# A change to a kernel

A Trainium2 kernel in raw Bass. Each change is traced through the code before it is run; then its result is given, and at the end why.

## The inputs

From the reference program:

~~~python
D_MODEL = 1024
BATCH = 1
SEQ = 256
DEPTH = 2
N_A_LAYERS = DEPTH // 2
N_B_LAYERS = DEPTH - N_A_LAYERS
DN_ALPHA = (2 * DEPTH) ** 0.25
DN_BETA = (8 * DEPTH) ** -0.25
LN_EPS = 1e-5
SSM_EXPAND = 2
SSM_D_INNER = SSM_EXPAND * D_MODEL
SSM_HEAD_DIM = 64
SSM_HEADS = SSM_D_INNER // SSM_HEAD_DIM
SSM_GROUPS = 4
SSM_STATE = 128
SSM_CONV = 4
SSM_CHUNK = 128
SSM_CONV_DIM = SSM_D_INNER + 2 * SSM_GROUPS * SSM_STATE
SSM_IN_DIM = SSM_D_INNER + SSM_CONV_DIM + SSM_HEADS
ATTN_HEAD_DIM = 64
ATTN_GROUPS = ((128, 1, 6), (512, 4, 5), (2048, 16, 5))
ATTN_HEADS = sum(g[2] for g in ATTN_GROUPS)
ATTN_WIDTH = ATTN_HEADS * ATTN_HEAD_DIM
ATTN_BLOCK = 128
N_BUCKETS = 32
MAX_DISTANCE = 2048
MOE_GROUPS = 4
MOE_EXPERTS_PER_GROUP = 8
MOE_TOP_K = 2
MOE_D_FF = 512
kernel_name = 'yoco_ssd_dilated_attn_hmoe'
~~~

The reference program's inputs, by name, type and shape:

~~~text
x: float32 [1, 256, 1024]
ssm_in_w: float32 [1, 1024, 5152]
ssm_conv_w: float32 [1, 4, 3072]
ssm_conv_b: float32 [1, 3072]
ssm_dt_bias: float32 [1, 32]
ssm_a_log: float32 [1, 32]
ssm_d: float32 [1, 32]
ssm_norm_w: float32 [1, 2048]
ssm_out_w: float32 [1, 2048, 1024]
kv_w: float32 [1024, 2048]
attn_q_w: float32 [1, 1024, 1024]
attn_o_w: float32 [1, 1024, 1024]
rel_bias: float32 [32, 16]
moe_group_w: float32 [2, 1024, 4]
moe_group_b: float32 [2, 4]
moe_expert_w: float32 [2, 4, 1024, 8]
moe_expert_b: float32 [2, 4, 8]
moe_gate_w: float32 [2, 4, 8, 1024, 512]
moe_up_w: float32 [2, 4, 8, 1024, 512]
moe_down_w: float32 [2, 4, 8, 512, 1024]
ln_g: float32 [2, 2, 1024]
ln_b: float32 [2, 2, 1024]
~~~

## The kernel

This version passes the check below. Parts that the changes do not touch are left out, as marked.

~~~python
import numpy as np
import concourse.bass as bass
from concourse import mybir
from contextlib import ExitStack
F32 = mybir.dt.float32
F32R = mybir.dt.float32r
ALU = mybir.AluOpType
ACT = mybir.ActivationFunctionType
AX = mybir.AxisListType
P = 128
D = 1024
S = 256
TB = S // P
KD = D // P
DI = 2048
NH = 32
HD = 64
G = 4
HG = NH // G
AH = 16
AGROUPS = ((0, 6), (6, 5), (11, 5))
E = 32
CAP = 64
NBLK = S // CAP
CAND = E * NBLK
NITEM = 44
assert CAND == P and NITEM >= E + (2 * S - E) // CAP + 5
# ... lines 28 to 35 stand in the diff
SCALE = HD ** -0.5
J_IN = 0
J_Z = J_IN + 6
J_OUT = J_Z + 8
J_MOE0 = J_OUT + 8
J_ATT = J_MOE0
J_MOE1 = J_ATT + 16
# ... lines 43 to 59 stand in the diff
            ln_g, ln_b, out):
    ctx = ExitStack()
    with ctx:
        def sem(name):
            return ctx.enter_context(nc.semaphore(name))
        arena_words = 28400
        with nc.sbuf_tensor("two_slots", [P, 2, SLOT], F32):
            with nc.sbuf_tensor("reach_down", [P, 4 * SLOT + C_HT + SLOT], F32) as reach_down:
                pass
        with nc.sbuf_tensor("four_slots", [P, 4, SLOT], F32):
            with nc.sbuf_tensor("reach_gate", [P, 4 * SLOT + C_WORK + SLOT], F32) as reach_gate:
                pass
        with nc.sbuf_tensor("five_slots", [P, 5, SLOT], F32):
            with nc.sbuf_tensor("reach_up", [P, 4 * SLOT + C_WORK + SLOT], F32) as reach_up:
                pass
        with nc.sbuf_tensor("split_ring", [P, RING, SLOT], F32R) as split_ring:
            pass
        ring = ctx.enter_context(nc.sbuf_tensor("ring", [P, RING, SLOT], F32))
        with nc.sbuf_tensor("split_arena", [P, arena_words], F32R) as split_arena:
            pass
        arena = ctx.enter_context(nc.sbuf_tensor("arena", [P, arena_words], F32))
        decay_rows = nc.dram_tensor("decay_rows", (NH, S), F32).ap()
        toeplitz_rows = nc.dram_tensor("toeplitz_rows", (AH, P // 4, 384), F32).ap()
        bank = [ctx.enter_context(nc.psum_tensor(f"bank{i}", [P, 512], F32)) for i in range(8)]
        top = [0]
        def take(n):
            v = arena[:, top[0]:top[0] + n]
            top[0] += n
            assert top[0] <= arena_words
            return v
        cst = take(C_END)
# ... lines 91 to 97 left out
        ident = cst[:, C_ID:C_ID + P]
        tri = cst[:, C_TRI:C_TRI + P]
        stri = cst[:, C_STRI:C_STRI + P]
        ones = cst[:, C_ONE:C_ONE + P]
        iota = cst[:, C_IOTA:C_IOTA + CAP]
# ... lines 103 to 106 left out
        threshold = take(2)
        prior = take(64)
        folded = take(2 * RC)
        lnst = take(64)
# ... lines 111 to 122 left out
        xw = take(512)
# ... lines 124 to 138 left out
        top[0] = work
        sel = take(TB * P).rearrange("p (t c) -> p t c", t=TB)
        selg = take(TB * P).rearrange("p (t c) -> p t c", t=TB)
# ... lines 142 to 151 left out
        ylow_at = top[0]
# ... lines 153 to 160 stand in the diff
        slot_of = take(TB * E).rearrange("p (t e) -> p t e", t=TB)
        slot_pair = take(2 * TB).rearrange("p (a t) -> p a t", a=2)
        assert top[0] <= spare
# ... lines 164 to 171 stand in the diff
        take(TB * D + CAP)
        moe_top = top[0]
        last_lnw = arena[:, lower_at:lower_at + 2 * D].rearrange("p (a d) -> p a d", a=2)
        assert work == C_WORK and hT_at == C_HT and lnw_at == C_HT + SLOT // 2 and moe_top <= arena_words
        selT = split_arena[:, selT_at:selT_at + S]
        y_high = split_arena[:, yhigh_at:yhigh_at + D]
# ... lines 178 to 184 stand in the diff
            return arena[:, at:at + 512]
        def sorted_slots(half):
            tiles = arena[:, (upper_at if half else lower_at):][:, 0:4 * 512]
            return bass.AP(tensor=tiles.tensor, offset=tiles.offset, ap=[list(tiles.ap[0]), [512, 4], [1, 512 + CAP]])
        top[0] = arena_words - 4096
        bias = take(AH * S).rearrange("p (h c) -> p h c", h=AH)
        top[0] = work
# ... lines 192 to 212 left out
        assert top[0] <= arena_words - 4096
        small = ctx.enter_context(nc.sbuf_tensor("small", [P, 2, NITEM + 2], mybir.dt.int32))
# ... lines 215 to 230 stand in the diff
        x_in, c_in, r_in, h_in, b_in = (sem(n) for n in ("x_in", "c_in", "r_in", "h_in", "b_in"))
        ln_in, last_ln_in = sem("ln_in"), sem("last_ln_in")
        dve_c, pool_c = sem("dve_c"), sem("pool_c")
        dt_mm, dt_a, dt_b, dt_c, dt_dve, acs_mm, dt_ready = (sem(n) for n in (
            "dt_mm", "dt_a", "dt_b", "dt_c", "dt_dve", "acs_mm", "dt_ready"))
        x_split = sem("x_split")
        dt_parts = sem("dt_parts")
        w_high, w_low_p, w_low_v = sem("w_high"), sem("w_low_p"), sem("w_low_v")
        ch_mm, ch_seed, ch_conv, ch_silu = sem("ch_mm"), sem("ch_seed"), sem("ch_conv"), sem("ch_silu")
        cb_mm, cb_ready, btok_mm, btok_ready = sem("cb_mm"), sem("cb_ready"), sem("btok_mm"), sem("btok_ready")
        xt_mm, xt_ready = sem("xt_mm"), sem("xt_ready")
# ... lines 242 to 248 left out
        tb_mm, tb_row, tb_out, tb_in = sem("tb_mm"), sem("tb_row"), sem("tb_out"), sem("tb_in")
        var_ready, rstd_ready = sem("var_ready"), sem("rstd_ready")
        mix_mm = sem("mix_mm")
        fold_row, fold_mm = sem("fold_row"), sem("fold_mm")
        warm = sem("warm")
        h_mixed = sem("h_mixed")
        h_ready = sem("h_ready")
        h_final = [sem(f"h_final{t}") for t in range(TB)]
        xn_ready = sem("xn_ready")
        hT_mm = sem("hT_mm")
        hT_a, hT_v = sem("hT_a"), sem("hT_v")
        aT_rest = sem("aT_rest")
        out_done = sem("out_done")
        att = {n: sem("att_" + n) for n in (
# ... lines 263 to 270 stand in the diff
            "slot_gate", "selT", "hid_turned", "hidT", "y_high", "y_low", "comb", "added",
            "end")} for L in range(2)]
        block = ctx.enter_context(nc.Block())
        def in_order(eng, s):
            n = [0]
            def link(ins):
                n[0] += 1
                ins.then_inc(s, 1)
                eng.wait_ge(s, n[0])
# ... lines 280 to 303 left out
        def guesses(eng, L, n):
            return [eng.value_load(first[0:1, L, i:i + 1], min_val=0, max_val=E - 1) for i in range(n)]
# ... lines 306 to 311 stand in the diff
            gain, shift = C_LNG + 2 * L * KD + k, C_LNB + 2 * L * KD + k
            return cst[:, gain:gain + 1], cst[:, shift:shift + 1]
        def two_homes(eng, kind, q):
            away = 4 * SLOT + C_HT if kind == 2 else 4 * SLOT + C_WORK
            at = ((q if kind == 2 else q + 1) & 1) * away
            if not isinstance(q, int):
                at = eng.snap(at, min_val=0, max_val=away)
            return (reach_gate, reach_up, reach_down)[kind][:, bass.ds(at, SLOT)]
        def split_low(eng, unit, i, done):
            eng.wait_ge(w_high, i)
# ... lines 322 to 324 left out
        def _(sp):
            first_slab = pre[0][2]
            sp.dma_start(by_tile(0)[:, 0], first_slab[:, 0]).then_inc(x_in, 16)
            sp.dma_start(hT[:, :, :], xT).then_inc(x_in, 16)
            sp.dma_start(by_tile(0)[:, 1], first_slab[:, 1]).then_inc(w_next, 16)
            def load(j, shape, src, pairs=None):
                if j >= RING:
                    n = j - RING + 1
                    sp.wait_ge(w_used, 2 * n if pairs is None else pairs * 12 + (2 * n + 1))
                sp.dma_start(shape(j), src).then_inc(w_full[j % RING], 16)
# ... lines 335 to 340 stand in the diff
                    here = slice(half * SLOT // 2, (half + 1) * SLOT // 2) if halves else slice(0, SLOT)
                    last_half = half if halves else 1
                    sp.wait_ge(w_used, (q + before) * 12 + (2 * (base - RING) + 4 * kind + 2 * last_half + e + 1))
                    fetch(L, expert, kind, ring[:, j % RING, here], w_second[j % RING] if half else w_full[j % RING], here)
            def ahead(L, base, before, q, kind, expert):
# ... lines 346 to 348 left out
                sp.wait_ge(w_full[j % RING], (q + before) * 16 + 16 * (j // RING))
# ... lines 350 to 360 left out
            def load_moe(L, base, before, guess):
                slots = sorted((slab_at(base, kind, e), kind, e) for kind in range(3) for e in range(2))
                for n, (j, kind, e) in enumerate(slots):
                    if L == 1 and n == 2:
                        outside_ring(L, base, before, guess)
                    sp.wait_ge(w_used, before * 12 + 2 * (j - RING + 1))
# ... lines 367 to 371 left out
                sp.wait_ge(moe[L]["logit"], TB * (L + 1))
                ahead(L, base, before, 1, 2, guess[2])
                sp.wait_ge(moe[L]["route"], L + 1)
                further = further_pairs(sp, L)
                def expert(i):
# ... lines 377 to 384 stand in the diff
                    both = [expert(bass.ds(q * 2 + i, 1)) for i in range(2)]
# ... lines 386 to 397 left out
            for j, shape, src in pre:
                if j == pre[-1][0]:
                    guess = likely_experts(0)
# ... lines 401 to 406 left out
            pairs0 = load_moe(0, J_MOE0, 0, guess)
# ... lines 408 to 420 left out
        def filled(eng, j, pairs=None):
# ... lines 422 to 425 left out
        CH = SLOT // 4
# ... lines 427 to 433 left out
        def low_chunk(eng, unit, done, j, c, pairs=None):
# ... lines 435 to 448 left out
        def _(pe):
# ... lines 450 to 623 left out
            def turn_mixed(L, t, half):
                pe.wait_ge(h_mixed, 2 * TB * L + 2 * t + half + 1)
                for k in range(4 * half, 4 * half + 4):
                    b = bank[t_bank(2 * L) + 2 * t + half]
                    last = nc.tensor.transpose(b[:, (k % 4) * P:(k % 4 + 1) * P], h[:, t, k * P:(k + 1) * P], ident)
                    if L == 0 and t == 0 and k == 0:
                        last.then_inc(w_used, 4)
# ... lines 631 to 638 left out
            last_blocks(0, 1)
# ... lines 640 to 646 stand in the diff
            last_blocks(1, 1)
# ... lines 648 to 655 left out
            def gather(L, half):
# ... lines 657 to 663 left out
                last.then_inc(m["gathered"], 1)
            def sort_tokens(L, tiles):
                m = moe[L]
                pe.wait_ge(m["sorted_sel"], L + 1)
                pe.wait_ge(m["low"], 2 * L + 2)
                for n in tiles:
# ... lines 670 to 672 left out
                    elif n > 2:
# ... lines 674 to 680 stand in the diff
                return 16 * {(0, 0, "first"): 1, (0, 1, "first"): 1, (0, 0, "last"): 2, (0, 1, "last"): 2, (0, 2, "last"): 1,
                             (1, 0, "first"): 2, (1, 1, "first"): 3, (1, 0, "last"): 3, (1, 1, "last"): 4,
                             (1, 2, "last"): 3}[L, kind, which]
            def expert_in(L, base, q, before, kind, out_bank, halves, between=None):
                home = two_homes(pe, kind, q)
                for k in range(KD):
                    if between:
                        between(k)
                    for e in range(2):
# ... lines 690 to 695 stand in the diff
                        last = mm(bank[out_bank][64 * e:64 * e + 64, :], exT[:, k, 64 * e:64 * e + 64], w,
                                  start=k == 0, stop=k == KD - 1)
                        if k % 4 == 3:
                            last.then_inc(w_used, 1)
            def gate(L, base, q, before, halves=None, between=None):
                def second_rows(k):
                    if between:
                        between(k)
                    if k == KD // 2:
                        pe.wait_ge(moe[L]["exT_v"], q + 1)
                pe.wait_ge(moe[L]["exT_a"], q + 1)
# ... lines 707 to 709 left out
            def expert_pair(L, base, q, before, following, halves=None, sort=False):
# ... lines 711 to 739 left out
                for c in range(2):
                    for k in range(4):
                        for e in range(2):
# ... lines 743 to 747 left out
                            at = (c * 4 + k) * 512
# ... lines 749 to 751 left out
                            if k == 3:
                                last.then_inc(w_used, 1)
# ... lines 754 to 762 left out
                if following:
# ... lines 764 to 782 stand in the diff
                active = rt[:, 380:381]
                mm(bank[5][:, 0:1], stri, active, start=True, stop=True).then_inc(m["place"], 1)
# ... lines 785 to 810 stand in the diff
                further = further_pairs(pe, L)
                one_less = pe.value_load(small[0:1, L, NITEM + 1:NITEM + 2], min_val=4, max_val=NITEM // 2 - 4)
# ... lines 813 to 819 left out
            pairs0 = experts(0, J_MOE0, None)
# ... lines 821 to 823 left out
            def project(u, products=(0, 1, 2)):
                kind, n, j, first, last_use = UNITS[u]
# ... lines 826 to 937 left out
        def _(pool):
            T = nc.gpsimd.tensor_tensor
# ... lines 940 to 942 left out
            for i in range(1, 24):
                if i % 3 != 1:
# ... lines 945 to 953 stand in the diff
# ... lines 954 to 958 left out
                T(xw.rearrange("p (r c) -> p r c", r=HG), xtok[:, g, 0, :].rearrange("p (r c) -> p r c", r=HG),
                  dts[:, 7, 0, heads].unsqueeze(2).to_broadcast([P, HG, HD]), ALU.mult).then_inc(xw_ready, 1)
            state_inputs(0)
            for g in range(G):
# ... lines 963 to 973 left out
                st = stats[:, g * TB:(g + 1) * TB]
# ... lines 975 to 1024 left out
        def _(act):
# ... lines 1026 to 1094 left out
            for i in range(2, 24):
# ... lines 1096 to 1101 left out
                    high_chunk(act, J_Z, i - 17)
# ... lines 1103 to 1108 stand in the diff
                if i == 15:
# ... lines 1110 to 1177 left out
            def copy_exT(L):
                m = moe[L]
                act.wait_ge(m["gathered"], 2 * L + 1)
                for k in range(4):
                    gain, shift = scale_of(L, k)
                    last = A(exT[:, k, :], bank[0][:, k * P:(k + 1) * P], ACT.Identity, scale=gain, bias=shift)
                last.then_inc(m["exT_a"], 1)
            def take_exT(L, base, q, before):
                at = slot_starts(act, L, q + 1)
                consumed(act, base, q, before, 8)
                for e in range(2):
                    last = A(exT[:, 0:4, e * CAP:(e + 1) * CAP], sorted_slots(0)[:, :, bass.ds(at[e], CAP)], ACT.Copy)
                last.then_inc(moe[L]["exT_a"], 1)
# ... lines 1191 to 1231 left out
            def experts(L, base, before):
                m = moe[L]
                act.wait_ge(m["gsub"], L + 1)
                ge = rt[:, 64:72]
                A(ge, ge, ACT.Exp).then_inc(m["gexp"], 1)
                act.wait_ge(m["dsub"], L + 1)
                A(rt[:, 72:74], rt[:, 72:74], ACT.Exp).then_inc(m["dexp"], 1)
# ... lines 1239 to 1246 stand in the diff
                with act.Fori(1, further) as q:
                    expert_pair(L, base, q, before, True)
                expert_pair(L, base, further, before, False)
                return further + 1
# ... lines 1251 to 1254 left out
            pairs0 = experts(0, J_MOE0, None)
# ... lines 1256 to 1320 left out
        def _(dve):
# ... lines 1322 to 1338 left out
            def fold_router(L):
                w = cst[:, C_RW + L * KD * RC:C_RW + (L + 1) * KD * RC].rearrange("p (k c) -> p k c", k=KD)
                shift = cst[:, C_LNB + 2 * L * KD:C_LNB + (2 * L + 1) * KD]
                product = shifted[L]
                link(times(product, w, shift.unsqueeze(2).to_broadcast([P, KD, RC])))
                link(V.tensor_reduce(folded[:, L * RC:(L + 1) * RC], product.rearrange("p k c -> p c k"), AX.X, ALU.add))
            def scale_router(L):
                w = cst[:, C_RW + L * KD * RC:C_RW + (L + 1) * KD * RC].rearrange("p (k c) -> p k c", k=KD)
                gain = cst[:, C_LNG + 2 * L * KD:C_LNG + (2 * L + 1) * KD]
                link(times(w, w, gain.unsqueeze(2).to_broadcast([P, KD, RC])))
                V.tensor_reduce(less_sums[L], w.rearrange("p k c -> p c k"), AX.X, ALU.add).then_inc(fold_row, 1)
# ... lines 1350 to 1355 left out
            def likely_pair(L):
                c = R_RB + L * RC
                score, best = prior[:, 0:E], prior[:, E:E + 8]
                at, same = prior_at, prior_same
                link(V.scalar_tensor_tensor(score.rearrange("p (g e) -> p g e", g=G),
                                            row[:, c:c + G].unsqueeze(2).to_broadcast([P, G, 8]), 16.0,
                                            row[:, c + 8:c + RC].rearrange("p (g e) -> p g e", g=G),
                                            ALU.mult, ALU.add))
                link(V.max(best, score))
                link(V.max_index(idx[:, 16:24], best, score))
                link(V.tensor_copy(at, idx[:, 16:24]))
# ... lines 1367 to 1387 left out
                V.tensor_copy(first[:, L, 0:3], at[:, 0:3]).then_inc(moe[L]["first"], 1)
# ... lines 1389 to 1486 left out
            def column_sums(st, src, t, c):
                at = (t * 2 + c) * 6
# ... lines 1489 to 1493 left out
            def normalise(n, src, st, t):
                if n != 1:
                    dve.wait_ge(hT_mm, 4 * n + 2 * t + 2)
                dve.wait_ge(rstd_ready, G + TB * n + t + 1)
                V.tensor_scalar(h[:, t, :], src[:, t, :], st[:, 24 + 2 * t:25 + 2 * t], st[:, 28 + t:29 + t],
                                ALU.subtract, ALU.mult).then_inc(xn_ready, 1)
            def mix_norm(n, mix, st):
                if n:
                    dve.wait_ge(h_ready, 1)
                for t in range(TB):
                    for c in range(2):
# ... lines 1505 to 1508 left out
                                               ALU.add).then_inc(h_mixed, 1)
# ... lines 1510 to 1517 stand in the diff
                    link(V.scalar_tensor_tensor(h[:, t, :], yacc[:, t, :], lnst[:, 24 + 2 * t:25 + 2 * t],
                                                last_lnw[:, 0, :], ALU.subtract, ALU.mult))
                    dve.wait_ge(rstd_ready, G + TB * 3 + t + 1)
# ... lines 1521 to 1538 left out
            def copy_hT():
# ... lines 1540 to 1547 left out
                for i in (1, 3, 0, 2):
# ... lines 1549 to 1551 left out
                        dve.wait_ge(hT_v, i // 2 + 1)
# ... lines 1553 to 1568 stand in the diff
                for k in range(4, KD):
                    gain, shift = scale_of(L, k)
# ... lines 1571 to 1578 stand in the diff
                                         sorted_slots(1)[:, :, bass.ds(at[e], CAP)])
                last.then_inc(moe[L]["exT_v"], 1)
# ... lines 1581 to 1586 left out
            def sort_selection(L):
                m = moe[L]
                group = before_group.unsqueeze(1).to_broadcast([P, TB, E])
                dve.wait_ge(m["place"], 2 * L + 2)
                link(V.tensor_copy(before_group, bank[4][:, 96:96 + E]))
                link(V.tensor_tensor(slot_of, group, mask, ALU.mult))
                link(V.tensor_tensor(slot_of, slot_of, gt, ALU.add))
                link(V.tensor_reduce(slot_pair[:, 0, :], slot_of, AX.X, ALU.max))
# ... lines 1595 to 1611 stand in the diff
                if sort:
# ... lines 1613 to 1618 left out
                V.tensor_copy(hidT.rearrange("p k c -> p (k c)"), bank[4][:, :]).then_inc(m["hidT"], 1)
# ... lines 1620 to 1634 stand in the diff
                    V.scalar_tensor_tensor(y_low[:, cc], bank[5 + c][:, :], slot_gate[:, 0:1], y_high[:, cc],
# ... lines 1636 to 1673 left out
            gt = r3(300, E)
# ... lines 1675 to 1686 left out
            def group_scores(t):
                link(V.scalar_tensor_tensor(goh[:, t, :], ix[:, t, 0:1].to_broadcast([P, 4]), 1.0, iota[:, 0:4],
                                            ALU.add, ALU.is_equal))
                link(V.tensor_tensor(tmp[:, t, :, :], lg[:, t, 8:RC].rearrange("p (g e) -> p g e", g=G),
                                     goh[:, t, :].unsqueeze(2).to_broadcast([P, G, 8]), ALU.mult))
                link(V.tensor_reduce(sl[:, t, :], tmp[:, t, :, :].rearrange("p g e -> p e g"), AX.X, ALU.add))
# ... lines 1693 to 1703 stand in the diff
                group_scores(1)
                best_experts(1)
                T(dd, etop[:, :, 1:2], etop[:, :, 0:1], ALU.subtract).then_inc(m["dsub"], 1)
                i8 = iota[:, 0:8].unsqueeze(1).to_broadcast([P, TB, 8])
                link(V.scalar_tensor_tensor(oh0, ix[:, :, 0:1].to_broadcast([P, TB, 8]), 1.0, i8, ALU.add, ALU.is_equal))
                link(V.scalar_tensor_tensor(oh1, ix[:, :, 1:2].to_broadcast([P, TB, 8]), 1.0, i8, ALU.add, ALU.is_equal))
# ... lines 1710 to 1716 stand in the diff
                    ins = T(sel[:, :, i * CAP:(i + 1) * CAP], iota.unsqueeze(1).to_broadcast([P, TB, CAP]),
# ... lines 1718 to 1727 stand in the diff
                link(V.tensor_scalar(rr, dd, 1.0, None, ALU.add))
# ... lines 1729 to 1731 left out
                link(T(oh0, oh0, pr[:, :, 0:1].to_broadcast([P, TB, 8]), ALU.mult))
# ... lines 1733 to 1773 stand in the diff
                with dve.Fori(1, further) as q:
                    expert_pair(L, base, q, before, True)
# ... lines 1776 to 1784 stand in the diff
            def projected(u):
                dve.wait_ge(att["proj"], u + 1)
                V.tensor_copy(unit_buffer(u), bank[u % 2][:, 0:512 if UNITS[u][0] == "V" else S]
                              ).then_inc(att["ev_v"], 1)
# ... lines 1789 to 1855 left out
            for i in (0, 2):
                scaled(i)
                scaled(i + 1)
                oT_rest(i)
# ... lines 1860 to 1868 stand in the diff
UNITS = [("K", i, J_ATT, i == 0, i == 3) for i in range(4)]
# ... lines 1870 to 1899 left out
def kernel(**inputs):
# ... lines 1901 to 1905 left out
    lay = lambda w: w.reshape(KD, P, -1).transpose(1, 0, 2).reshape(P, -1)
# ... lines 1907 to 1917 left out
    router = [np.concatenate([a["moe_group_w"][i], np.zeros((D, 4), f),
                              a["moe_expert_w"][i].transpose(1, 0, 2).reshape(D, E)], 1) for i in range(2)]
    consts = np.concatenate([
        a["ssm_conv_w"][0].reshape(4, 24, P).transpose(2, 1, 0).reshape(P, 96),
        a["ssm_conv_b"][0].reshape(24, P).T,
# ... lines 1923 to 1933 stand in the diff
# ... lines 1934 to 1938 left out
    arrays = {
# ... lines 1940 to 1943 left out
# ... lines 1944 to 1950 stand in the diff
    r = run(nc, [{"in_" + n: v for n, v in arrays.items()}], core_ids=[0])
    return r.results[0]["out_0"]
~~~

## The check

Each version is built for the chip and then run in the instruction-level simulator with its race detector on. The run must end, and the outputs must be finite and agree with the reference within bounds. A version can fail by a data race, a semaphore race, a deadlock, NaN or inf, wrong values, a read of memory that it has not written, or a refusal by the build. The simulator fills memory that was never written with NaN and refuses most reads of bytes that still belong to an earlier tile. The race detector takes semaphore waits and drains, with what follows from them, as order. Queue order serves between TensorE's matmuls and transposes, except in the row-tile case below; on another engine it does not order a compute instruction's write after an earlier compute instruction's read, whatever the distance. It also counts as data races, when nothing orders them, two engines on one PSUM bank and 32-partition quadrant, reads included; two matmuls from different row tiles of one tiling mode into one bank and quadrant; and two Pool instructions in which different Q7 cores both read or both write the same 16 partitions, the cores being counted from each operand's start partition. A wait on an engine's compute instruction covers its earlier compute instructions. Most reads of SBUF or PSUM bytes last written under another tensor's name are refused, padding included.

## Change 1, to the kernel above

~~~diff
--- before.py
+++ after.py
@@ -28,8 +28,8 @@
 RING = 6
 SLOT = 4096
 NSPLIT = 3
-C_WORK = 8250
-C_HT = 3939
+C_WORK = 8251
+C_HT = 3940
 WARM = 6
 ALPHA = 4.0 ** 0.25
 EPS = 1e-5
@@ -43,17 +43,18 @@
 PLACE = {J_MOE0: ((0, 2), (1, 3), (4, 5)), J_MOE1: ((2, 1), (3, 4), (0, 5))}
 C_CW, C_CB, C_NW = 0, 96, 120
 C_ID, C_TRI, C_STRI, C_ONE, C_IOTA = 136, 264, 392, 520, 648
-C_RW = C_IOTA + 64
+C_DTW = C_IOTA + 64
+C_RW = C_DTW + KD * NH
 RC = 40
-C_DTW = C_RW + 2 * KD * RC
-C_LNG = C_DTW + KD * NH
+C_LNG = C_RW + 2 * KD * RC
 C_LNB = C_LNG + 4 * KD
 C_EXP = C_LNB + 4 * KD
 C_THR = C_EXP + 1
 C_K = C_THR + 1
 C_SUM4 = C_K + 1
 C_BLK = C_SUM4 + NH
-C_END = C_BLK + 8
+C_NEXT = C_BLK + 8
+C_END = C_NEXT + 1
 R_DTB, R_AL, R_DS, R_RB = 0, 32, 64, 96
 R_END = R_RB + 2 * RC
 def program(nc, x, xT, consts, rows, in_w, out_w, kv_w, q_w, o_w, bias_pack, gate_w, up_w, down_w,
@@ -153,8 +154,8 @@
         take(D)
         upper_at = top[0]
         take(TB * D)
-        rank_item = take(TB * NITEM).rearrange("p (t i) -> p t i", t=TB)
-        gate_item = take(TB * NITEM).rearrange("p (t i) -> p t i", t=TB)
+        product_at = top[0]
+        take(2 * TB * NITEM)
         counts = take(P)
         before_group = take(NH)
         place_of = take(2)
@@ -164,8 +165,9 @@
         yacc = h
         top[0] = spare + 2 * SLOT
         routing_at = top[0]
-        tables = take(2 * TB * CAND).rearrange("p (a t c) -> p a t c", a=2, t=TB)
-        tablesT = take(2 * TB * P)
+        tables = take(2 * TB * (CAND + 1)).rearrange("p (a t c) -> p a t c", a=2, t=TB)
+        first_half_at = top[0]
+        take(2 * S)
         is_item = take(NITEM)
         rt = take(480)
         lower_at = top[0]
@@ -178,7 +180,7 @@
         y_low = split_arena[:, ylow_at:ylow_at + D]
         h_high = split_arena[:, upper_at:upper_at + TB * D].rearrange("p (t d) -> p t d", t=TB)
         h_low = split_arena[:, yhigh_at:yhigh_at + TB * D].rearrange("p (t d) -> p t d", t=TB)
-        sorted_sel = split_arena[:, routing_at:routing_at + TB * 2 * S].rearrange("p (t c) -> p t c", t=TB)
+        sorted_sel = [split_arena[:, at:at + 2 * S] for at in (first_half_at, C_DTW)]
         slot_numbers = hid
         def sorted_tile(k):
             at = lower_at + k * 512 if k < 4 else upper_at + (k - 4) * 512
@@ -215,16 +217,18 @@
         idx = ctx.enter_context(nc.sbuf_tensor("idx", [P, 32], mybir.dt.uint32))
         first = ctx.enter_context(nc.sbuf_tensor("first", [P, 2, 4], mybir.dt.int32))
         starts = ctx.enter_context(nc.sbuf_tensor("starts", [P, 2, NITEM], mybir.dt.int32))
+        columns = ctx.enter_context(nc.sbuf_tensor("columns", [P, 2, NITEM], mybir.dt.int32))
         decays = [arena[:, hT_at:hT_at + KD * S], dec_flat]
         def dec_view(g):
             return decays[g % 2].rearrange("p (r c i) -> p r c i", r=HG, c=TB)
         acs_rows = sq[0:NH, 0:S]
         shifted = [a.rearrange("p (k c) -> p k c", k=KD)
-                   for a in (xw[:, 0:KD * RC], arena[:, routing_at:routing_at + KD * RC])]
+                   for a in (xw[:, 0:KD * RC], arena[:, product_at:product_at + KD * RC])]
         bp = dec_flat[0:32, 0:384 * 2 + AH]
         trow = dec_flat[0:AH, 1024:1024 + 384]
         w_full = [sem(f"w_full{i}") for i in range(RING)]
         w_second = {i: sem(f"w_second{i}") for i in (0, 1, 3)}
+        w_ahead = sem("w_ahead")
         piece_low = sem("piece_low")
         w_used = sem("w_used")
         w_next = sem("w_next")
@@ -263,8 +267,7 @@
             "proj", "ev_a", "ev_v", "score", "negmax", "prob", "pt", "ptc", "pv", "oc",
             "den", "root", "lse", "wexp", "o", "oT", "oTa", "oTl")}
         routing = {n: sem("route_" + n) for n in (
-            "first", "logit", "gsub", "gexp", "dsub", "dexp", "mask", "rank", "active", "place", "table", "turned",
-            "turnedc", "item", "listed", "ranked", "route", "sel", "gathered",
+            "first", "logit", "gsub", "gexp", "dsub", "dexp", "mask", "rank", "active", "place", "item", "listed", "route", "sel", "gathered",
             "high", "low", "sorted_sel", "sorted", "stored_a", "stored_v")}
         moe = [routing | {n: sem(f"moe{L}_" + n) for n in (
             "exT_a", "exT_v", "silu", "hid", "slot_sel", "slot_turned",
@@ -306,6 +309,8 @@
         def slot_starts(eng, L, q):
             return [eng.value_load(starts[0:1, L, bass.ds(q * 2 + e, 1)], min_val=0, max_val=2 * S - 1)
                     for e in range(2)]
+        def table_columns(eng, L, q):
+            return [eng.value_load(columns[0:1, L, bass.ds(q * 2 + e, 1)], min_val=0, max_val=CAND) for e in range(2)]
         def slab_at(base, kind, e):
             return base + PLACE[base][kind][e]
         def scale_of(L, k):
@@ -335,6 +340,17 @@
             def fetch(L, expert, kind, home, done, here=slice(0, SLOT)):
                 w = (gate_w, up_w, down_w)[kind]
                 sp.dma_start(home, w[L, bass.ds(expert, 1), :, here].rearrange("e p x -> p (e x)")).then_inc(done, 16)
+            def first_halves(L, base, before, kind, second, next_first):
+                j, ahead_j = slab_at(base, kind, 1), slab_at(base, kind, 0)
+                other = two_homes(sp, kind, 2)
+                for half in range(2):
+                    here = slice(half * SLOT // 2, (half + 1) * SLOT // 2)
+                    sp.wait_ge(w_used, before * 12 + (12 + 2 * (base - RING) + 4 * kind + 2 * half + 2))
+                    fetch(L, second, kind, ring[:, j % RING, here], w_second[j % RING] if half else w_full[j % RING], here)
+                    if half:
+                        sp.wait_ge(w_full[ahead_j % RING], before * 16 + (32 + 16 * (ahead_j // RING)))
+                    fetch(L, next_first, kind, other[:, here],
+                          w_full[ahead_j % RING] if half else w_ahead, here)
             def slab_of_pair(L, base, before, q, kind, e, expert, halves=False):
                 j = slab_at(base, kind, e)
                 for half in range(2 if halves else 1):
@@ -377,8 +393,10 @@
                     return sp.value_load(small[0:1, L, i], min_val=0, max_val=E - 1)
                 def rest_of_pair(q, second, next_first=None, edge=None):
                     for kind in range(3):
-                        slab_of_pair(L, base, before, q, kind, 1, second,
-                                     halves=edge == ("last" if kind == 2 else "first"))
+                        if edge == "first" and kind < 2:
+                            first_halves(L, base, before, kind, second, next_first)
+                            continue
+                        slab_of_pair(L, base, before, q, kind, 1, second)
                         if next_first is not None:
                             ahead(L, base, before, q + 1, kind, next_first)
                 def whole_pair(q, edge=None):
@@ -640,7 +658,7 @@
             last_blocks(1, 0)
             def keep_clock(n, b):
                 for i in range(n):
-                    last = mm(bank[b][:, :], ident, cst[:, C_RW:C_RW + 512], start=True, stop=True)
+                    last = mm(bank[b][:, :], ident, cst[:, C_ID:C_ID + 512], start=True, stop=True)
                     if i == 0:
                         first = last
                 return first
@@ -674,7 +692,7 @@
                         pe.wait_ge(m["stored_v"] if n % 2 == 0 else m["stored_a"], 4 * L + (n - 1) // 2)
                     for t in range(TB):
                         for part in (h_high, h_low):
-                            last = mm(bank[n % 3][:, :], part[:, t, k * P:(k + 1) * P], sorted_sel[:, t, :],
+                            last = mm(bank[n % 3][:, :], part[:, t, k * P:(k + 1) * P], sorted_sel[t],
                                       start=t == 0 and part is h_high, stop=t == TB - 1 and part is h_low)
                     last.then_inc(m["sorted"], 1)
             def second_half(L, kind, which):
@@ -690,6 +708,8 @@
                         j = slab_at(base, kind, e)
                         if k == 0:
                             filled(pe, j, q if before is None else before + q)
+                            if kind == 0 and not e and not isinstance(q, int):
+                                pe.wait_ge(w_ahead, 32 * (L + 1))
                         if k == KD // 2 and halves and e:
                             pe.wait_ge(w_second[j % RING], second_half(L, kind, halves))
                         w = wide(j)[:, k, :] if e else home[:, k * 512:(k + 1) * 512]
@@ -764,19 +784,19 @@
                     up(L, base, q + 1, before, halves)
             def experts(L, base, before):
                 m = moe[L]
-                keep_clock(3, 6)
+                keep_clock(5, 6)
                 pe.wait_ge(m["mask"], L + 1)
                 mask = rt[:, 0:TB * E].rearrange("p (t e) -> p t e", t=TB)
                 b = bank[4]
                 mm(b[:, 0:E], stri, mask[:, 0, :], start=True, stop=True)
                 mm(b[:, E:2 * E], stri, mask[:, 1, :], start=True, stop=False)
-                mm(b[:, E:2 * E], ones, mask[:, 0, :], start=False, stop=True)
+                mm(b[:, E:2 * E], ones, mask[:, 0, :], start=False, stop=True).then_inc(m["rank"], 1)
                 for i in range(NBLK):
                     for t in range(TB):
-                        last = mm(b[i * E:(i + 1) * E, 2 * E:2 * E + 1], mask[:, t, :], ones[:, 0:1],
+                        last = mm(bank[6][i * E:(i + 1) * E, 0:1], mask[:, t, :], ones[:, 0:1],
                                   start=t == 0, stop=t == TB - 1)
                 last.then_inc(m["rank"], 1)
-                keep_clock(1, 6)
+                keep_clock(1, 7)
                 pe.wait_ge(xn_ready, 4 * L + TB)
                 gather(L, 0)
                 pe.wait_ge(m["active"], 2 * L + 1)
@@ -785,26 +805,15 @@
                 pe.wait_ge(m["active"], 2 * L + 2)
                 mm(bank[4][:, 96:96 + E], counts, stri[:, 0:E], start=True, stop=True).then_inc(m["place"], 1)
                 gather(L, 1)
-                pe.wait_ge(m["table"], L + 1)
-                for a in range(2):
-                    for t in range(TB):
-                        c = (a * TB + t) * P
-                        last = nc.tensor.transpose(bank[6][:, c:c + P], tables[:, a, t, :], ident)
-                last.then_inc(m["turned"], 1)
                 def lists(k):
                     if k == 2:
                         pe.wait_ge(m["item"], 2 * L + 1)
                         mm(bank[5][0:1, 64:64 + NITEM], cst[:, C_EXP:C_EXP + 1], is_item, start=True, stop=True)
                         mm(bank[5][0:1, 128:128 + NITEM], ones[:, 0:1], is_item, start=True, stop=True)
+                        mm(bank[5][0:1, 256:256 + NITEM], cst[:, C_NEXT:C_NEXT + 1], is_item, start=True, stop=True)
                         pe.wait_ge(m["item"], 2 * L + 2)
                         mm(bank[5][0:1, 192:192 + NITEM], place_of[:, 1:2], is_item, start=True,
                            stop=True).then_inc(m["listed"], 1)
-                    if k == 4:
-                        pe.wait_ge(m["turnedc"], L + 1)
-                        for i in range(2 * TB):
-                            last = mm(bank[7][:, i * NITEM:(i + 1) * NITEM], tablesT[:, i * P:(i + 1) * P], is_item,
-                                      start=True, stop=True)
-                        last.then_inc(m["ranked"], 1)
                 gate(L, base, 0, before, between=lists)
                 up(L, base, 0, before)
                 pe.wait_ge(m["route"], L + 1)
@@ -945,9 +954,6 @@
                     split_low(pool, nc.gpsimd, i, w_low_p)
                 if i >= 20:
                     low_chunk(pool, nc.gpsimd, piece_low, J_Z, i - 20)
-                if i == 8:
-                    pool.wait_ge(tb_row, 1)
-                    pool.dma_start(toeplitz_rows, trow.unsqueeze(1).to_broadcast([AH, P // 4, 384])).then_inc(tb_out, 16)
             def state_inputs(g):
                 heads = slice(g * HG, (g + 1) * HG)
                 if g == 0:
@@ -1103,6 +1109,9 @@
                 if i == 10:
                     act.wait_ge(btok_mm, 1)
                     A(btok.rearrange("p g n -> p (g n)"), bank[6][:, :], ACT.Copy).then_inc(btok_ready, 1)
+                if i == 9:
+                    act.wait_ge(tb_row, 1)
+                    act.dma_start(toeplitz_rows, trow.unsqueeze(1).to_broadcast([AH, P // 4, 384])).then_inc(tb_out, 16)
                 if i == 11:
                     act.wait_ge(acs_row, 1)
                     act.dma_start(decay_rows, acs_rows).then_inc(acs_out, 16)
@@ -1239,8 +1248,6 @@
                 act.wait_ge(xn_ready, 4 * L + TB)
                 A(h_high, h[:, :, :], ACT.Copy).then_inc(m["high"], 1)
                 copy_exT(L)
-                act.wait_ge(m["turned"], L + 1)
-                A(tablesT, bank[6][:, :], ACT.Copy).then_inc(m["turnedc"], 1)
                 act.wait_ge(m["route"], L + 1)
                 further = further_pairs(act, L)
                 expert_pair(L, base, 0, before, True, True)
@@ -1510,8 +1517,8 @@
                         dve.wait_ge(h_mixed, turn)
                         column_sums(st, h, t, c)
                     variance(st, t)
-                for t in range(TB):
-                    normalise(n, h, st, t)
+                dve.wait_ge(rstd_ready, G + TB * n + TB)
+                normalise(n, h, st, 0)
             def last_norm():
                 dve.wait_ge(last_ln_in, 96)
                 for t in range(TB):
@@ -1553,16 +1560,17 @@
                     two = slice(2 * i, 2 * i + 2)
                     V.tensor_tensor(aT_low[:, two, :], hT[:, two, :], aT_high[:, two, :],
                                     ALU.subtract).then_inc(aT_rest, 1)
-            def slots(n):
-                return iota.unsqueeze(1).unsqueeze(1).to_broadcast([P, TB, n, CAP])
-            def of_pair(table, q):
-                return table[:, :, bass.ds(q * 2, 2)].unsqueeze(3).to_broadcast([P, TB, 2, CAP])
-            def select_slots(m, q):
+            def select_slots(m, q, at):
                 sc = selc.rearrange("p t (e c) -> p t e c", e=2)
-                V.tensor_tensor(sc, slots(2), of_pair(rank_item, q), ALU.is_equal).then_inc(m["end"], 1)
+                for e in range(2):
+                    last = V.tensor_tensor(sc[:, :, e, :], iota.unsqueeze(1).to_broadcast([P, TB, CAP]),
+                                           tables[:, 0, :, bass.ds(at[e], 1)].to_broadcast([P, TB, CAP]), ALU.is_equal)
+                last.then_inc(m["end"], 1)
                 dve.wait_ge(m["end"], q + 1)
-                V.tensor_tensor(selg.rearrange("p t (e c) -> p t e c", e=2), sc, of_pair(gate_item, q),
-                                ALU.mult).then_inc(m["slot_sel"], 1)
+                for e in range(2):
+                    last = V.tensor_tensor(selg.rearrange("p t (e c) -> p t e c", e=2)[:, :, e, :], sc[:, :, e, :],
+                                           tables[:, 1, :, bass.ds(at[e], 1)].to_broadcast([P, TB, CAP]), ALU.mult)
+                last.then_inc(m["slot_sel"], 1)
             def copy_exT(L):
                 m = moe[L]
                 dve.wait_ge(m["gathered"], 2 * L + 2)
@@ -1571,8 +1579,7 @@
                     last = V.tensor_scalar(exT[:, k, :], bank[1][:, (k - 4) * P:(k - 3) * P], gain, shift,
                                            ALU.mult, ALU.add)
                 last.then_inc(m["exT_v"], 1)
-            def take_exT(L, base, q, before):
-                at = slot_starts(dve, L, q + 1)
+            def take_exT(L, base, q, before, at):
                 consumed(dve, base, q, before, 8)
                 for e in range(2):
                     last = V.tensor_copy(exT[:, 4:8, e * CAP:(e + 1) * CAP],
@@ -1595,17 +1602,18 @@
                 link(V.tensor_reduce(slot_pair[:, 1, :], slot_of, AX.X, ALU.add))
                 link(V.tensor_tensor(slot_pair[:, 1, :], slot_pair[:, 1, :], slot_pair[:, 0, :], ALU.subtract))
                 dve.wait_ge(m["low"], 2 * L + 1)
-                dve.wait_ge(m["ranked"], L + 1)
                 for t in range(TB):
-                    last = V.tensor_scalar(sorted_sel[:, t, :], slot_numbers, slot_pair[:, 0, t:t + 1], None, ALU.is_equal)
+                    last = V.tensor_scalar(sorted_sel[t], slot_numbers, slot_pair[:, 0, t:t + 1], None, ALU.is_equal)
                 link(last)
                 for t in range(TB):
-                    last = V.scalar_tensor_tensor(sorted_sel[:, t, :], slot_numbers, slot_pair[:, 1, t:t + 1],
-                                                  sorted_sel[:, t, :], ALU.is_equal, ALU.add)
+                    last = V.scalar_tensor_tensor(sorted_sel[t], slot_numbers, slot_pair[:, 1, t:t + 1],
+                                                  sorted_sel[t], ALU.is_equal, ALU.add)
                 last.then_inc(m["sorted_sel"], 1)
                 dve.wait_ge(m["sorted_sel"], L + 1)
             def expert_pair(L, base, q, before, following, sort=False):
                 m = moe[L]
+                if following:
+                    columns_at, at = table_columns(dve, L, q + 1), slot_starts(dve, L, q + 1)
                 dve.wait_ge(m["silu"], q + 1)
                 consumed(dve, base, q, before, 8)
                 V.tensor_tensor(hid[:, :], silu_g[:, :], bank[3][:, :], ALU.mult).then_inc(m["hid"], 1)
@@ -1620,15 +1628,19 @@
                 if sort:
                     store_sorted(L, 3)
                 if following and not sort:
-                    take_exT(L, base, q, before)
+                    take_exT(L, base, q, before, at)
                 if following:
-                    select_slots(m, q + 1)
+                    select_slots(m, q + 1, columns_at)
                 if sort:
+                    if L == 0:
+                        fold_router(1)
+                        scale_router(1)
+                        likely_pair(1)
                     store_sorted(L, 5)
                     store_sorted(L, 7)
                     dve.wait_ge(m["stored_a"], 4 * L + 4)
                     dve.wait_ge(m["stored_v"], 4 * L + 4)
-                    take_exT(L, base, q, before)
+                    take_exT(L, base, q, before, at)
                 def rest(c):
                     cc = slice(c * 512, (c + 1) * 512)
                     dve.wait_ge(m["y_high"], q * 2 + (c + 1))
@@ -1693,11 +1705,9 @@
             def best_experts(t):
                 link(V.max(etop[:, t, :], sl[:, t, :]))
                 link(V.max_index(ix[:, t, :], etop[:, t, :], sl[:, t, :]))
-            def experts(L, base, before):
+            def experts(L, base, before, guess):
                 m = moe[L]
                 T = V.tensor_tensor
-                dve.wait_ge(m["first"], L + 1)
-                guess = guesses(dve, L, 2)
                 V.memset(cnt[:, 9:10], 0.0).then_inc(m["hid"], 1)
                 best_group(L, 1)
                 T(ge, lg[:, :, 0:4], gtop[:, :, 0:1].to_broadcast([P, TB, 4]), ALU.subtract).then_inc(m["gsub"], 1)
@@ -1710,7 +1720,8 @@
                 link(T(sl, oh0, oh1, ALU.add))
                 T(mask.rearrange("p t (g e) -> p t g e", g=G), goh.unsqueeze(3).to_broadcast([P, TB, G, 8]),
                   sl.unsqueeze(2).to_broadcast([P, TB, G, 8]), ALU.mult).then_inc(m["mask"], 1)
-                dve.wait_ge(m["rank"], L + 1)
+                normalise(2 * L, h, lnst, 1)
+                dve.wait_ge(m["rank"], 2 * L + 1)
                 link(V.scalar_tensor_tensor(gt, bank[4][:, 0:2 * E].rearrange("p (t e) -> p t e", t=TB), 1.0, mask,
                                             ALU.add, ALU.mult))
                 for i, e in enumerate(guess):
@@ -1718,10 +1729,12 @@
                             gt[:, :, bass.ds(e, 1)].to_broadcast([P, TB, CAP]), ALU.is_equal)
                 ins.then_inc(m["sel"], 1)
                 active = rt[:, 380:381]
-                T(active, bank[4][:, 2 * E:2 * E + 1], threshold[:, L:L + 1], ALU.is_gt).then_inc(m["active"], 1)
-                V.tensor_copy(counts, bank[4][:, 2 * E:2 * E + 1].to_broadcast([P, P])).then_inc(m["active"], 1)
+                dve.wait_ge(m["rank"], 2 * L + 2)
+                T(active, bank[6][:, 0:1], threshold[:, L:L + 1], ALU.is_gt).then_inc(m["active"], 1)
+                V.tensor_copy(counts, bank[6][:, 0:1].to_broadcast([P, P])).then_inc(m["active"], 1)
+                V.memset(tables[:, :, :, 0:1], 0.0)
                 for b in range(NBLK):
-                    V.tensor_scalar(tables[:, 0, :, b * E:(b + 1) * E], gt, -1.0 * CAP * b, None, ALU.add)
+                    V.tensor_scalar(tables[:, 0, :, 1 + b * E:1 + (b + 1) * E], gt, -1.0 * CAP * b, None, ALU.add)
                 dve.wait_ge(m["gexp"], L + 1)
                 link(V.tensor_reduce(gval, ge, AX.X, ALU.add))
                 dve.wait_ge(m["dexp"], L + 1)
@@ -1733,41 +1746,34 @@
                 link(T(oh1, oh1, pr[:, :, 1:2].to_broadcast([P, TB, 8]), ALU.mult))
                 link(T(oh0, oh0, oh1, ALU.add))
                 for b in range(NBLK):
-                    ins = T(tables[:, 1, :, b * E:(b + 1) * E].rearrange("p t (g e) -> p t g e", g=G),
+                    T(tables[:, 1, :, 1 + b * E:1 + (b + 1) * E].rearrange("p t (g e) -> p t g e", g=G),
                             goh.unsqueeze(3).to_broadcast([P, TB, G, 8]),
                             oh0.unsqueeze(2).to_broadcast([P, TB, G, 8]), ALU.mult)
-                ins.then_inc(m["table"], 1)
                 dve.wait_ge(m["place"], 2 * L + 1)
                 link(V.scalar_tensor_tensor(cnt[:, 0:1], bank[5][:, 0:1], 4.0, active, ALU.add, ALU.mult))
                 link(T(cnt[:, 1:2], cnt[:, 0:1], first_at[:, L:L + 1], ALU.add))
                 T(is_item, iota[:, 0:NITEM], cnt[:, 1:2].to_broadcast([P, NITEM]), ALU.is_equal).then_inc(m["item"], 1)
-                copy_exT(L)
                 dve.wait_ge(m["place"], 2 * L + 2)
                 link(T(slot_of[:, 0, :], bank[4][:, 96:96 + E], cst[:, C_SUM4:C_SUM4 + E], ALU.mult))
                 link(V.tensor_reduce(place_of[:, 0:1], slot_of[:, 0, :], AX.X, ALU.add))
                 T(place_of[:, 1:2], place_of[:, 0:1], cst[:, C_THR:C_THR + 1], ALU.add).then_inc(m["item"], 1)
+                copy_exT(L)
                 dve.wait_ge(m["listed"], L + 1)
                 link(V.tensor_copy(small[0:1, L, 0:NITEM], bank[5][0:1, 64:64 + NITEM]))
+                link(V.tensor_copy(columns[0:1, L, :], bank[5][0:1, 256:256 + NITEM]))
                 link(V.tensor_scalar(starts[0:1, L, :], bank[5][0:1, 192:192 + NITEM], -0.5, 0.0, ALU.add, ALU.max))
                 taken = bank[5][0:1, 130:128 + NITEM].rearrange("p (i two) -> p i two", two=2)
                 link(V.tensor_reduce(cnt[0:1, 5:6], taken[:, :, 0], AX.X, ALU.add))
                 link(V.tensor_scalar(small[0:1, L, NITEM:NITEM + 1], cnt[0:1, 5:6], 5.0, None, ALU.max))
                 link(V.tensor_scalar(small[0:1, L, NITEM + 1:NITEM + 2], cnt[0:1, 5:6], -1.0, 4.0, ALU.add, ALU.max))
                 V.tensor_copy(cnt[:, 6:7], cnt[:, 0:1]).then_inc(m["route"], 1)
-                n = TB * NITEM
-                dve.wait_ge(m["ranked"], L + 1)
-                link(V.tensor_copy(rank_item.rearrange("p t i -> p (t i)"), bank[7][:, 0:n]))
-                link(V.tensor_copy(gate_item.rearrange("p t i -> p (t i)"), bank[7][:, n:2 * n]))
                 dve.wait_ge(m["route"], L + 1)
                 further = further_pairs(dve, L)
-                select_slots(m, 0)
+                select_slots(m, 0, [e + 1 for e in guess])
                 sort_selection(L)
                 residual(L, 0)
                 expert_pair(L, base, 0, before, True, True)
                 if L == 0:
-                    fold_router(1)
-                    scale_router(1)
-                    likely_pair(1)
                     likely_second(1)
                     likely_third(1)
                     likely_numbers(1)
@@ -1776,9 +1782,11 @@
                 expert_pair(L, base, further, before, False)
                 return further + 1
             dve.wait_ge(h_in, 16)
+            dve.wait_ge(moe[0]["first"], 1)
+            likely = guesses(dve, 0, 2)
             mix_norm(0, lambda t, c: bank[4 + 2 * t + c][:, :], lnst)
             first_choices(0)
-            pairs0 = experts(0, J_MOE0, None)
+            pairs0 = experts(0, J_MOE0, None, likely)
             for t in range(TB):
                 normalise(1, yacc, lnst, t)
             copy_hT()
@@ -1860,9 +1868,11 @@
                 oT_rest(i + 1)
             for c in range(4):
                 low_chunk(dve, V, w_low_v, J_ATT + 14, c, pairs0)
+            dve.wait_ge(moe[1]["first"], 2)
+            likely = guesses(dve, 1, 2)
             mix_norm(2, lambda t, c: bank[2 * t + c][:, :], lnst)
             first_choices(1)
-            experts(1, J_MOE1, pairs0)
+            experts(1, J_MOE1, pairs0, likely)
             last_norm()
 SORT_ORDER = (0, 1, 2, 3, 4, 6, 5, 7)
 COMBINE = ((0, 0, 7), (1, 0, 4), (0, 1, 0), (1, 1, 1))
@@ -1923,11 +1933,11 @@
         a["ssm_norm_w"][0].reshape(16, P).T,
         np.eye(P, dtype=f), (k[:, None] <= k[None]).astype(f), (k[:, None] < k[None]).astype(f),
         np.ones((P, P), f), np.broadcast_to(np.arange(1, CAP + 1, dtype=f), (P, CAP)),
-        lay(router[0]), lay(router[1]), lay(a["ssm_in_w"][0][:, 5120:5152]),
+        lay(a["ssm_in_w"][0][:, 5120:5152]), lay(router[0]), lay(router[1]),
         a["ln_g"].reshape(4 * KD, P).T, a["ln_b"].reshape(4 * KD, P).T,
         (k % E).astype(f)[:, None], (k // E * CAP + 0.5).astype(f)[:, None], k.astype(f)[:, None],
         (k[:, None] % NH == np.arange(NH)[None]).astype(f),
-        np.broadcast_to(CAP * np.arange(8, dtype=f), (P, 8))], 1)
+        np.broadcast_to(CAP * np.arange(8, dtype=f), (P, 8)), (k + 1).astype(f)[:, None]], 1)
     rows = np.concatenate([a["ssm_dt_bias"][0], a["ssm_a_log"][0], a["ssm_d"][0]]
                           + [b for i in range(2) for b in (a["moe_group_b"][i], np.full(4, -3.0e38, f),
                                                              a["moe_expert_b"][i].reshape(-1))])
@@ -1944,7 +1954,7 @@
         "gate_w": expert_in(a["moe_gate_w"]), "up_w": expert_in(a["moe_up_w"]),
         "down_w": expert_out(a["moe_down_w"]), "ln_g": ca(a["ln_g"]), "ln_b": ca(a["ln_b"]),
     }
-    nc = bacc.Bacc("TRN2", target_bir_lowering=False, num_devices=1)
+    nc = bacc.Bacc("TRN2", target_bir_lowering=False, num_devices=1, dynamic_dma_scratch_size=8192)
     args = [nc.dram_tensor("in_" + n, v.shape, F32, kind="ExternalInput").ap() for n, v in arrays.items()]
     args.append(nc.dram_tensor("out_0", (1, S, D), F32, kind="ExternalOutput").ap())
     program(nc, *args)
~~~

### Trace

1. Hunks in order.
- Constants: C_DTW moves ahead of C_RW, column C_NEXT is added, and C_WORK and C_HT rise by 1.
- Arena: `product_at` (176 words) replaces rank_item/gate_item, `tables` has 129 columns, `first_half_at` takes 512 words, and `sorted_sel` becomes two views.
- New int32 `columns` and semaphore `w_ahead`; four route semaphores are dropped.
- SP: `first_halves` for kinds 0 and 1.
- PE: keep_clock reads C_ID; counts go to bank 6; the table turns are gone; one list goes into bank 5 at 256.
- The Toeplitz DMA moves from Pool to ACT; ACT loses the tablesT copy.
- DVE: the second normalise, copy_exT, the fold and the guesses move; select_slots reads `tables` directly.
- Host: reordered constants, C_NEXT = k+1, and the DMA scratch set to 8192.

2. Space. The ring is 6·4096·4 = 98304 bytes and the arena 28400·4 = 113600, together 211904. `small` is 2·46·4 = 368, idx 128, first 32, starts 352, columns 352. The total is 213136. With 16 KiB of scratch the limit is about 212,800, about 300 bytes short. With 8192 it is about 221,000, which fits. The moved Toeplitz DMA no longer uses the software path.

3. Arena tail. The away gate home starts at 2·SLOT + C_WORK = 16443. The up home ends at 24635, taken as `routing_at`. Then 516 + 512 + 44 + 480 + 2112 = 3664 gives 28299, below 28400. The 176 words before `spare` keep their size. One constant column and one word in C_WORK and C_HT match for the assert.

4. Does `sorted_sel[1]` destroy live constants? It covers 512 words from C_DTW: 256 of dt weights and 256 of layer 0's 320 router words. Layer 1's router begins 320 words past C_RW, untouched. Layer 0's logits are consumed before the mask, and dt weights belong to the SSM phase. Reading these bytes as `cst` afterwards would be a read under another name; `cst[:, C_ID:C_ID + 512]` takes 136..648 (ident, tri, stri, ones), so the clock matmuls avoid it. Writes and reads of the view both go through split_arena.

5. Removed wait `ranked` before `sorted_sel`. It guarded reads of tablesT, and the view overlaid tables. Now the first half starts after the 516 table words and no tablesT reader exists. Nothing is left for that wait to protect.

6. Rank and banks. PE increments rank twice a layer; DVE waits 2L+1 for bank 4 and 2L+2 for bank 6. DVE's bank 4 read is linked before `active`, and PE waits active 2L+2 before writing bank 4 at 96. Bank 6's counts are read before that same increment; PE's clock matmul meanwhile is in bank 7. Bank 5: DVE reads column 0 and links it before `item` 2L+1, which PE awaits before the lists. The new list is issued before the `listed` increment. Column groups 0/32/64/96 of the counts use all 128 rows, so no two row tiles arise.

7. Could copy_exT's move deadlock? PE at k=2 needs item 2L+2, which DVE now issues before copy_exT. At k=4 PE needs exT_v; copy_exT needs gathered 2L+2, which PE issued before gate. The order is acyclic.

8. Second normalise. `dve.wait_ge(rstd_ready, G + TB * n + TB)` supplies both rstd values. The later `link` on gt covers the h write for DVE's own reads. lnst is not a routing buffer in the printed lines.

9. Table columns. Candidate k sits at column k+1 and an absent item gives 0. Column 0 is memset to 0, and iota starts at 1, so it selects nothing. The maximum is 128, inside 129. Pair 0 uses guess e, so column e+1 of block 0. The value_loads follow the `route` wait. Both halves of `sc` precede the one `end` increment, and the wait precedes selg. Dropping tablesT leaves no unwritten column: 1 + 4·32 = 129.

10. first_halves, base 22, layer 0. The waits are 12 + 32 + 4·kind + 2·half + 2: 46, 48 for gate, 50, 52 for up. Pair 0's gate brings w_used to 46 after k=3 (both experts) and 48 after k=7. Words 0..2047 are k=0..3, so half 0 of `second` and of pair 2's home is free at 46. Pair 2's gate home is (2+1)&1 = 1, the same as pair 0's. The values agree with what was consumed.

11. Semaphores there. w_ahead gets 16 from kind 0 and 16 from kind 1, so 32 per layer. PE's gate for a register q waits 32·(L+1), which both DMAs must complete; the Trainium skill says only the full count means landed. In up no wait is needed, since gate precedes it. Half 1 first waits w_full at 32 + 16·(j//RING), so pair 1's slab has arrived before the next increment. If pair 2's gate were issued with an integer q, the wait would be skipped; that PE loop is left out, but ACT and DVE use `Fori(1, further)`.

12. Are the "last" halves lost? `halves=edge == ("last" if kind == 2 else "first")` disappears, and kind 2 under "last" would now load whole with no w_second increment. PE's map has (0, 2, "last"): 1. The map also gives (0, 0, "last"): 2, which the old rest_of_pair could not produce with edge "last", so some left-out line, presumably `whole_pair(q, edge)`, issues last halves for kinds 0 and 1. Whether it also does kind 2 is not printed. If rest_of_pair were called with "last", PE would hang; no printed line makes that call.

13. `product_at` as tail. The upper tiles span 2048 words; sorted_slots(1) for tile 7 may run 64 words past, onto product_at, when a start exceeds 448. rank_item used to fill it. At layer 0, fold_router(1) now runs before take_exT and writes 320 words there under arena. That spills over counts and 16 words of before_group; PE's `place` and sort_selection have consumed both. At layer 1 nothing rewrites it, so it holds layer 0's products or attention data. Attention's layout is left out, so a split-named overlay cannot be shown.

14. likely_pair's printed lines contain no PE wait, so running it inside the sort pair adds no cycle. The guesses wait first 1 and 2; layer 1's comes from likely_numbers(1), before attention. SP already consumes layer 0's in its preloads.

15. Toeplitz DMA on ACT at i = 9 waits tb_row and increments tb_out by 16, as before. The issuing engine is legal for a plain DMA.

16. No printed line shows a fault. The riskiest new access is pair 2's early half-slab, closed by `pe.wait_ge(w_ahead, 32 * (L + 1))`. The remaining doubts are kind 2's last halves (a hang) and layer 1's tail words (a refused read), both resting on unseen lines. The forecast is a pass.

Verdict before the run: it passes the check (chance of passing: 68 in 100).

### Result

The version passed the check. It also gave the right result on a Trainium2 chip.

## Why change 1 passed

A near version failed with a data race:

~~~text
PsumBankConflict: PSUM bank conflict (core 0): DVE READ(bank4) and the earlier PE WRITE(bank4) both use PSUM bank 4, partitions 0-31, and nothing orders them: the earlier instruction is PE instruction #1160 and engine DVE is only synchronized with PE instructions through #1158.
Prior Instruction I-2489 :  PE Matmult out=[dt.float32@bank4_set+64:[[512, 32], [1, 1]]] in=[dt.float32@arena_set+520:[[28400, 128], [1, 1]], dt.float32@arena_set+25739:[[28400, 128], [1, 32]]] start_tensor_calc=False stop_tensor_calc=True tile_size=(128, 32) tile_position=(0, 0) 
[cut]
~~~

From that version to this one:

~~~diff
--- before.py
+++ after.py
@@ -794,8 +794,8 @@
                 for i in range(NBLK):
                     for t in range(TB):
-                        last = mm(b[i * E:(i + 1) * E, 2 * E:2 * E + 1], mask[:, t, :], ones[:, 0:1],
+                        last = mm(bank[6][i * E:(i + 1) * E, 0:1], mask[:, t, :], ones[:, 0:1],
                                   start=t == 0, stop=t == TB - 1)
                 last.then_inc(m["rank"], 1)
-                keep_clock(1, 6)
+                keep_clock(1, 7)
                 pe.wait_ge(xn_ready, 4 * L + TB)
                 gather(L, 0)
@@ -1731,6 +1731,6 @@
                 active = rt[:, 380:381]
                 dve.wait_ge(m["rank"], 2 * L + 2)
-                T(active, bank[4][:, 2 * E:2 * E + 1], threshold[:, L:L + 1], ALU.is_gt).then_inc(m["active"], 1)
-                V.tensor_copy(counts, bank[4][:, 2 * E:2 * E + 1].to_broadcast([P, P])).then_inc(m["active"], 1)
+                T(active, bank[6][:, 0:1], threshold[:, L:L + 1], ALU.is_gt).then_inc(m["active"], 1)
+                V.tensor_copy(counts, bank[6][:, 0:1].to_broadcast([P, P])).then_inc(m["active"], 1)
                 V.memset(tables[:, :, :, 0:1], 0.0)
                 for b in range(NBLK):
~~~

Change 1 splits the rank signal. DVE now waits only `m["rank"], 2 * L + 1`, given by the last `stri`/`ones` matmul, and then reads `bank[4][:, 0:2 * E]` into `gt`. PE does not stop there: it goes straight on to the counts matmuls.

In the near version those wrote `b[i * E:(i + 1) * E, 2 * E:2 * E + 1]`, the same bank 4. The message fits. `bank4_set+64` is column 2·32, partitions 0-31, i = 0. Its operand at arena word 25739 is 25707 + 32, `mask[:, 1, :]`, so t = 1, as `start_tensor_calc=False` and `stop_tensor_calc=True` also show. DVE was synchronized through #1158, likely the `ones` matmul, and #1160 is two later. The DVE read is not named but is likely the `gt` one.

The rule is in the message and the PSUM skill page: two engines on one bank and quadrant need order, even at disjoint columns. Here the counts go to `bank[6]`, which DVE reads only after `2 * L + 2`, and the following clock matmul goes to bank 7. PE's next write to bank 4 waits for `m["active"], 2 * L + 2`.

In the kernel before the change, one rank increment came after all of these matmuls, so DVE read bank 4 only once they were done.

The trace in hindsight. Step 6 decided it: it pairs rank 2L+1 with bank 4 and 2L+2 with bank 6, and puts the clock matmul in bank 7. It does not say outright that the counts matmuls run while DVE reads bank 4, which is the window the near version fell into; the last step ranked `w_ahead` as riskier. Steps 12 and 13 rested on left-out lines (`whole_pair`, the attention layout), and steps 11 and 14 partly so. For these inputs the pass settles the doubts of 12 and 13 in the simulator: no hang over kind 2's last halves and no refused read past the upper tiles.

To carry over. When one semaphore increment is split so that a reader may start earlier, list what the producer still writes after the new, earlier increment, and check by PSUM bank and quadrant, not by column, that none of it meets the reader.
